# A change to a kernel

A Trainium2 kernel in Tile for eight cores. Each change is traced through the code before it is run; then its result is given, and at the end why.

## The inputs

From the reference program:

~~~python
D_MODEL = 1024
BATCH = 1
SEQ = 256
DEPTH = 2
CHUNK = 64
N_A = DEPTH // 2
N_B = DEPTH - N_A
N_DENSE = (DEPTH + 1) // 2
N_MOE = DEPTH // 2
CONV_WIDTH = 31
HEAD_DIM = 64
N_HEADS = D_MODEL // HEAD_DIM
N_KV_HEADS = 4
GROUP = N_HEADS // N_KV_HEADS
WINDOW_CHUNKS = 2
NUM_BUCKETS = 32
MAX_DISTANCE = 128
D_FF = 2816
N_EXPERTS = 8
TOP_K = 2
D_FF_EXPERT = 3584
EPS = 1e-6
kernel_name = "yoco_conformer_swa_sink_moe"
_drawn_inputs = setup_float32
def setup_float32(seed: int = 0) -> dict:
    key = jax.random.key(0)
    ks = jax.random.split(key, 32)
    f32 = jnp.float32
    def nrm(k, shape, fan_in):
        return jax.random.normal(k, shape, f32) * (fan_in ** -0.5)
    def gain(k, shape):
        return jnp.ones(shape, f32) + 0.01 * jax.random.normal(k, shape, f32)
    def small(k, shape, scale=0.01):
        return scale * jax.random.normal(k, shape, f32)
    D = D_MODEL
    return {
        "x": jax.random.normal(ks[0], (BATCH, SEQ, D), f32),
        "norm_mix_g": gain(ks[1], (DEPTH, D)),
        "norm_ffn_g": gain(ks[2], (DEPTH, D)),
        "conv_pw1_w": nrm(ks[3], (N_A, D, 2 * D), D),
        "conv_pw1_b": small(ks[4], (N_A, 2 * D)),
        "conv_dw_w": nrm(ks[5], (N_A, CONV_WIDTH, D), CONV_WIDTH),
        "conv_dw_b": small(ks[6], (N_A, D)),
        "conv_ln_g": gain(ks[7], (N_A, D)),
        "conv_ln_b": small(ks[8], (N_A, D)),
        "conv_pw2_w": nrm(ks[9], (N_A, D, D), D),
        "conv_pw2_b": small(ks[10], (N_A, D)),
        "kv_norm_g": gain(ks[11], (D,)),
        "w_k": nrm(ks[12], (D, N_KV_HEADS * HEAD_DIM), D),
        "w_v": nrm(ks[13], (D, N_KV_HEADS * HEAD_DIM), D),
        "w_q": nrm(ks[14], (N_B, D, N_HEADS * HEAD_DIM), D),
        "attn_sinks": small(ks[15], (N_B, N_HEADS), 0.5),
        "w_o": nrm(ks[16], (N_B, N_HEADS * HEAD_DIM, D), N_HEADS * HEAD_DIM),
        "rel_bias": small(ks[17], (NUM_BUCKETS, N_HEADS), 0.5),
        "ffd_w_gate": nrm(ks[18], (N_DENSE, D, D_FF), D),
        "ffd_w_up": nrm(ks[19], (N_DENSE, D, D_FF), D),
        "ffd_w_down": nrm(ks[20], (N_DENSE, D_FF, D), D_FF),
        "moe_router_w": nrm(ks[21], (N_MOE, D, N_EXPERTS), D),
        "moe_router_b": small(ks[22], (N_MOE, N_EXPERTS)),
        "moe_w_gate": nrm(ks[23], (N_MOE, N_EXPERTS, D, D_FF_EXPERT), D),
        "moe_w_up": nrm(ks[24], (N_MOE, N_EXPERTS, D, D_FF_EXPERT), D),
        "moe_w_down": nrm(ks[25], (N_MOE, N_EXPERTS, D_FF_EXPERT, D), D_FF_EXPERT),
        "final_norm_g": gain(ks[26], (D,)),
    }
def setup_float32(seed=0):
    import zlib
    import numpy as np
    out = dict(_drawn_inputs(seed))
    spreads = {}
    factors = {'kv_norm_g': 8.0,
     'attn_sinks': 64.0,
     'final_norm_g': 31.468,
     'conv_ln_b': 2.895,
     'moe_router_b': 8.0}
    for name, (base, spread) in spreads.items():
        noise = np.random.default_rng([zlib.crc32(name.encode()), seed]).standard_normal(out[name].shape)
        drawn = base * np.exp(spread * noise) if base else spread * noise
        out[name] = __import__('jax').numpy.asarray(drawn.astype(out[name].dtype))
    for name, factor in factors.items():
        out[name] = (out[name] * factor).astype(out[name].dtype)
    return out
def setup_inputs():
    return {k: jnp.asarray(v).astype(jnp.bfloat16) for k, v in setup_float32(0).items()}
~~~

## The kernel

This version passes the check below. Parts that the changes do not touch are left out, as marked.

~~~python
from contextlib import ExitStack
import concourse.bass as bass
from concourse import mybir
BF = mybir.dt.bfloat16
F32 = mybir.dt.float32
U32 = mybir.dt.uint32
ALU = mybir.AluOpType
AF = mybir.ActivationFunctionType
AX = mybir.AxisListType
E8 = ("core_a", "core_b", "hbm")
E4 = ("core_a", "core_b")
EPS = 1e-6
PREF = 10
DENSE = 3
PRE = 3
GROUPS = [list(range(8))]
BUCKET_RUNS = [
    (15, 0, 37), (14, 37, 64), (13, 64, 82), (12, 82, 96), (11, 96, 105), (10, 105, 112), (9, 112, 116),
    (8, 116, 120), (7, 120, 121), (6, 121, 122), (5, 122, 123), (4, 123, 124), (3, 124, 125), (2, 125, 126),
    (1, 126, 127), (0, 127, 128), (17, 128, 129), (18, 129, 130), (19, 130, 131), (20, 131, 132),
    (21, 132, 133), (22, 133, 134), (23, 134, 135), (24, 135, 139), (25, 139, 143), (26, 143, 150),
    (27, 150, 159), (28, 159, 173), (29, 173, 191),
]
def input_shard_spec():
    return {
        "conv_dw_w": (None, None, E8),
        "conv_dw_b": (None, E8),
# ... lines 28 to 45 left out
def kernel(tc, ins, outs):
    nc = tc.nc
    out = outs[0][0]
    with ExitStack() as st:
# ... lines 50 to 55 left out
        dp = st.enter_context(tc.tile_pool(name="dram", bufs=1, space=bass.MemoryType.DRAM))
        ET = mybir.EngineType
        with tc.manual_schedule(engines={ET.PE, ET.DVE, ET.Activation, ET.SP, ET.Pool}):
            body(tc, nc, ins, out, cp, dw, wp, ap, tp, pp, dp)
def body(tc, nc, ins, out, cp, dw, wp, ap, tp, pp, dp):
    V, S, G, T = nc.vector, nc.scalar, nc.gpsimd, nc.tensor
    cur = {}
    def open_next():
        if not cur["stages"]:
            return
        name, make = cur["stages"].pop(0)
        dsts = make()
        cc = tc.collective(replica_groups=GROUPS, shared_outs=[d[:] for d in dsts], sems=len(dsts), stream=name)
        cur.update(cc=cc, h=cc.__enter__(), dsts=dsts, n=0)
    def send(src, pattern, kind="repeat"):
        h, dst, sem = cur["h"], cur["dsts"][cur["n"]], cur["h"].sems[cur["n"]]
        inc = h.remote_dma_broadcast_einops(dst[:], src, remote_sem=sem, **{kind: pattern})
        h.wait_inc(sem, inc, acquire=[dst[:]])
        cur["n"] += 1
        if cur["n"] == len(cur["dsts"]):
            cur["cc"].__exit__(None, None, None)
            open_next()
        return dst
    def by8(t):
        return t[:].rearrange_multi_partition("(q j) f -> q j f", j=8)
    def halves(shape, dt, name, tags=None):
        return lambda: [ap.tile(shape, dt, name=f"{name}{k}", tag=tags[k] if tags else f"{name}{k}") for k in range(2)]
    def rec_tiles():
        return [ap.tile([128, 8, W], BF, name=f"rec{n}", tag=("A21", "rec1", "rec2")[n]) for n, W in enumerate((128, 64, 64))]
    cur["stages"] = [
        ("cs", halves([128, 8, 2], F32, "csA")),
        ("v", halves([128, 8, 128], BF, "vT", ("A20", "A21"))),
        ("x1", halves([128, 8, 128], BF, "x1T", ("A30", "A31"))),
        ("act", halves([128, 8, 384], BF, "actT", ("DG", "A0"))),
        ("x2", halves([128, 8, 128], BF, "x2T", ("A20", "A21"))),
        ("o", halves([128, 8, 128], BF, "oA", ("A30", "A31"))),
        ("xp", halves([128, 8, 81], F32, "xp")),
        ("rec", rec_tiles),
        ("out", lambda: [ap.tile([128, 8, 256], BF, name="oall", tag="A1")]),
    ]
    AG = "R p f -> S p R f"
    CH = "R q j f -> S (R q) j f"
    def psum(tag, dt=F32, n=512):
        return pp.tile([128, n], dt, name=f"ps_{tag}", tag=tag)
    H = range(2)
    sync = nc.sync.dma_start
    pool_dma = nc.gpsimd.dma_start
    x = ins["x"][0]
    X = ap.tile([128, 2, 1024], BF, name="X", tag="A0")
    VA = ap.tile([32, 128], BF, name="VA")
    VB = ap.tile([12, 128], BF, name="VB")
    VC = ap.tile([2, 128], BF, name="VC")
    GN = ap.tile([128, 4, 8], BF, name="GN")
    relb = ap.tile([32, 2], BF, name="relb")
    sync(out=VA[0:31, :], in_=ins["conv_dw_w"][0])
    sync(out=GN[:, 0:2, :], in_=ins["norm_mix_g"].rearrange("l (p j) -> p l j", j=8))
    sync(out=VA[31:32, :], in_=ins["conv_dw_b"][:, :])
    for kt in H:
        sync(out=X[:, kt, :], in_=x[kt * 128:(kt + 1) * 128, :])
    pid = nc.sync.partition_id()
    D = [wp.tile([128, 8, 512], BF, name=f"D{n}", tag="w")[:].rearrange("p a b -> p (a b)") for n in range(DENSE)]
    W1 = D[0][:, 0:2048].rearrange("p (j h n) -> p j h n", j=8, h=2)
    W2 = D[0][:, 2048:3072].rearrange("p (j n) -> p j n", j=8)
    WK, WV = (D[0][:, c:c + 512].rearrange("p (j n) -> p j n", j=8) for c in (3072, 3584))
    WG, WU = (d[:, 0:2816].rearrange("p (j n) -> p j n", j=8) for d in D[1:])
    WQ, WO = (d[:, 2816:3840].rearrange("p (j n) -> p j n", j=8) for d in D[1:])
    w1v = ins["conv_pw1_w"][0].rearrange("(p j) n -> p j n", p=128)
    for h in (1, 0):
        for q in H:
            sync(out=W1[:, 4 * q:4 * q + 4, h, :], in_=w1v[:, 4 * q:4 * q + 4, bass.ds(pid * 128 + h * 1024, 128)])
    sync(out=VC[0:1, :], in_=ins["conv_pw1_b"][0:1, bass.ds(pid * 128, 128)])
    sync(out=VC[1:2, :], in_=ins["conv_pw1_b"][0:1, bass.ds(pid * 128 + 1024, 128)])
    sync(out=VB[11:12, :], in_=ins["norm_ffn_g"][1:2, bass.ds(pid * 128, 128)])
    io8 = ap.tile([128, 8], F32, name="io8")
    G.iota(io8[:], pattern=[[1, 8]], base=0, channel_multiplier=0, allow_small_or_imprecise_dtypes=True)
    pidf = ap.tile([128, 1], F32, name="pidf")
    sync(out=pidf[:], in_=io8[:, bass.ds(pid, 1)])
    WR = dw.tile([128, 8], BF, name="WR")
    rbs = ap.tile([128, 8], BF, name="rbs")
    BR = ap.tile([128, 2, 129], BF, name="BR")
    sinkb = ap.tile([128, 1], BF, name="sinkb")
    gf4 = ap.tile([4, 256], BF, name="gf4")
    def small_loads(n):
        if n == 0:
# ... lines 140 to 143 left out
            pool_dma(out=VB[0:8, :], in_=ins["norm_ffn_g"][1].rearrange("(a b) -> a b", b=128))
        else:
            pool_dma(out=GN[:, 2, :], in_=ins["norm_ffn_g"][0].rearrange("(p j) -> p j", j=8))
            pool_dma(out=GN[:, 3, :], in_=ins["kv_norm_g"][:].rearrange("(p j) -> p j", j=8))
# ... lines 148 to 152 left out
    xo = ap.tile([128, 2, 128], BF, name="xo")
    sync(out=xo[:], in_=x.rearrange("(k p) c -> p k c", p=128)[:, :, bass.ds(pid * 128, 128)])
    for q in range(2):
        sync(out=W2[:, 4 * q:4 * q + 4, :], in_=ins["conv_pw2_w"][0].rearrange("(p j) n -> p j n", p=128)[:, 4 * q:4 * q + 4, :])
    for t, nm_ in ((WG, "ffd_w_gate"), (WU, "ffd_w_up")):
        for q in range(8):
            sync(out=t[:, q, :], in_=ins[nm_][0].rearrange("(p j) n -> p j n", p=128)[:, q, :])
    for q in H:
        sync(out=WQ[:, 4 * q:4 * q + 4, :], in_=ins["w_q"][0].rearrange("(p j) n -> p j n", p=128)[:, 4 * q:4 * q + 4, :])
    for t, nm_ in ((WK, "w_k"), (WV, "w_v")):
        sync(out=t, in_=ins[nm_].rearrange("(p j) n -> p j n", p=128))
    WKV = dw.tile([128, 8, 2, 64], BF, name="WKV")
    WD = dw.tile([128, 3, 8, 128], BF, name="WD")
    V.memset(WD[0:32, 2, :, :], 0.0)
    wdv = ins["ffd_w_down"][0].rearrange("(r q) n -> q r n", q=352)
    for q in range(4):
        for i in H:
            sync(out=WD[:, i, 2 * q:2 * q + 2, :], in_=wdv[i * 128:i * 128 + 128, 2 * q:2 * q + 2, :])
        sync(out=WD[32:128, 2, 2 * q:2 * q + 2, :], in_=wdv[256:352, 2 * q:2 * q + 2, :])
    WF = dw.tile([128, 8, 16], BF, name="WF")
    for q in H:
        sync(out=WO[:, 4 * q:4 * q + 4, :], in_=ins["w_o"][0].rearrange("(p j) n -> p j n", p=128)[:, 4 * q:4 * q + 4, :])
    wg = ins["moe_w_gate"][0, 0]
    wu = ins["moe_w_up"][0, 0]
    wd = ins["moe_w_down"][0, 0]
    wtiles = []
    def load_next():
        n = len(wtiles)
        if n >= 21:
            return
        t = wp.tile([128, 8, 512], BF, name="w", tag="w")
        wtiles.append(t)
        for s in range(8):
            if n < 14:
                f, src = n // 2, (wg, wu)[n % 2]
                for c0, c1 in (((0, 512),) if s % 2 or n >= PREF else ((0, 256), (256, 512))):
                    sync(out=t[:, s, c0:c1], in_=src[s * 128:(s + 1) * 128, f * 512 + c0:f * 512 + c1])
            else:
                i, h = divmod((n - 14) * 8 + s, 2)
                sync(out=t[:, s, :], in_=wd[i * 128:(i + 1) * 128, h * 512:(h + 1) * 512])
    for _ in range(PRE):
        load_next()
    tb = ap.tile([2, 192], BF, name="tb")
    wrm = cp.tile([128, 1], F32, name="wrm")
    V.memset(wrm[:], 0.0)
    S.activation(wrm[:], wrm[:], AF.Tanh)
    dz = cp.tile([128, 512], BF, name="dz")
    V.memset(dz[:], 0.0)
    def warm(n, tag="y"):
        p = psum(tag)
        for _ in range(n):
            T.matmul(p[:], dz[:, 0:128], dz[:], start=True, stop=True)
    ident = cp.tile([128, 128], BF, name="ident")
    G.memset(ident[:], 0.0)
    G.affine_select(out=ident[:], in_=ident[:], compare_op=ALU.not_equal, fill=1.0, base=0, pattern=[[-1, 128]], channel_multiplier=1)
    V.memset(BR[:, 0, 0:64], -1e30)
    ident32 = cp.tile([128, 144], F32, name="ident32")
    V.memset(ident32[:], 0.0)
    onesb = cp.tile([128, 128], BF, name="onesb")
    V.memset(onesb[:], 1.0)
    mhalf = cp.tile([128, 1], F32, name="mhalf")
    V.memset(mhalf[:], -0.5)
    up = ap.tile([128, 286], BF, name="up")
    V.memset(up[:, 0:30], 0.0)
    kv = ap.tile([128, 320], BF, name="kv")
    V.memset(kv[:, 0:64], 0.0)
    V.tensor_copy(ident32[:, 0:128], ident[:])
    acts = [ap.tile([128, 3, 128], BF, name=f"act{kt}") for kt in H]
    io128 = ap.tile([128, 128], F32, name="io128")
    G.iota(io128[:], pattern=[[1, 128]], base=-4096, channel_multiplier=0, allow_small_or_imprecise_dtypes=True)
    ut = ap.tile([128, 128], BF, name="ut")
    G.memset(ut[:], 1.0)
    G.affine_select(out=ut[:], in_=ut[:], compare_op=ALU.is_gt, fill=0.0, base=0, pattern=[[1, 128]], channel_multiplier=-1)
    G.affine_select(out=ut[:], in_=ut[:], compare_op=ALU.not_equal, fill=-4096.0, base=0, pattern=[[1, 128]], channel_multiplier=-1)
    flip = ap.tile([128, 128], BF, name="flip")
# ... lines 228 to 232 left out
    def rstd_of(dst, src):
        V.tensor_scalar(dst, src, 1.0 / 1024, EPS, op0=ALU.mult, op1=ALU.add)
        G.tensor_tensor(dst, dst, mhalf[:, 0:1], ALU.pow)
    def spread(dst, col):
        T.matmul(dst, col.broadcast_to([128, 128]), ident32[:, 0:128], start=True, stop=True)
    def rb_tile(col):
        prb = psum("m")
        spread(prb[:, 0:128], col)
        rb = tp.tile([128, 128], F32, name="rb", tag="rb")
        S.copy(rb[:], prb[:, 0:128])
        return rb
    warm(6)
    psv = psum("m", BF, 1024)
    T.transpose(psv[:, 0:32], VA[:], ident[0:32, 0:32])
    VT = ap.tile([128, 32], F32, name="VT")
    V.tensor_copy(VT[:], psv[:, 0:32])
    g0 = ap.tile([128, 8], F32, name="g0")
    V.tensor_copy(g0[:], GN[:, 0, :])
    VH = ap.tile([128, 31], F32, name="VH")
    V.tensor_scalar_mul(VH[:], VT[:, 0:31], 0.5)
    DG = ap.tile([128, 31, 128], BF, name="DG", tag="DG")
    def dgs(eng, a, b):
        for k in range(a, b):
            if eng is S:
                S.activation(DG[:, k, :], ident[:], AF.Copy, scale=VH[:, k:k + 1])
            else:
                eng.tensor_scalar_mul(DG[:, k, :], ident[:], VH[:, k:k + 1])
    xT = ap.tile([128, 2, 8, 128], BF, name="xT", tag="A1")
    rs0 = []
    dgs(V, 0, 6)
    for kt in H:
        px = psum("y", BF, 1024)
        xv = X[:, kt, :].rearrange("t (p j) -> t j p", j=8)
        for j in range(8):
            T.transpose(px[:, j * 128:(j + 1) * 128], xv[:, j, :], ident[:])
        junk = ap.tile([128, 1024], BF, name="junk", tag="B3")
        ss0 = tp.tile([128, 1], F32, name="ss0", tag="ss0")
# ... lines 270 to 272 left out
        r = tp.tile([128, 1], F32, name="rs0", tag="rs0")
        rstd_of(r[:], ss0[:])
        rs0.append(r)
    warm(3, "g")
    dgs(S, 16, 25)
    dgs(V, 6, 16)
    small_loads(1)
    def pw1_mm():
        ps = []
        for kt in H:
            pg = psum("g")
            pa = psum("u")
            ps.append((pg, pa))
        for h, a in ((1, 0), (0, 1)):
            for kt in H:
                for j in range(8):
                    T.matmul(ps[kt][a][:, 0:128], W1[:, j, h, :], xT[:, kt, j, :], start=(j == 0), stop=(j == 7))
            if h == 1:
                rbs_ = [rb_tile(rs0[kt][:]) for kt in H]
        return ps, rbs_
    ps1, rb0 = pw1_mm()
    dgs(S, 25, 31)
    psw = psum("m", BF, 1024)
    T.transpose(psw[:, 0:2], VC[:], ident[0:2, 0:2])
    VD = ap.tile([128, 2], F32, name="VD")
    V.tensor_copy(VD[:], psw[:, 0:2])
    hb = ap.tile([128, 1], F32, name="hb")
    V.tensor_scalar_mul(hb[:], VD[:, 1:2], 0.5)
    def glu(kt):
        pg, pa = ps1[kt]
        rb = rb0[kt]
        gs = tp.tile([128, 128], F32, name="gs", tag="t0")
        V.tensor_mul(gs[:], pg[:, 0:128], rb[:])
        th = tp.tile([128, 128], F32, name="th", tag="t1")
        S.activation(th[:], gs[:], AF.Tanh, bias=hb[:], scale=0.5)
        a2 = tp.tile([128, 128], F32, name="a2", tag="t2")
        V.tensor_mul(a2[:], pa[:, 0:128], rb[:])
        V.tensor_scalar_add(a2[:], a2[:], VD[:, 0:1])
        V.scalar_tensor_tensor(up[:, 30 + kt * 128:158 + kt * 128], th[:], 1.0, a2[:], op0=ALU.add, op1=ALU.mult)
# ... lines 312 to 315 left out
    def taps(kt, a, b):
        for k in range(a, b):
            T.matmul(pc[kt][:, 0:128], DG[:, k, :], up[:, k + kt * 128:k + kt * 128 + 128], start=(k == 0), stop=(k == 30))
    def conv_out(kt):
        cb = tp.tile([128, 2, 128], BF, name="cb", tag="cb")
        V.tensor_scalar_add(cb[:, 0, :], pc[kt][:, 0:128], VT[:, 31:32])
        S.activation(cb[:, 1, :], pc[kt][:, 0:128], AF.Square, bias=VT[:, 31:32])
        cbs[kt] = cb
    def conv_stat(kt):
        pst = psum("m")
        for a in H:
            T.matmul(pst[:, a:a + 1], cbs[kt][:, a, :], onesb[:, 0:1], start=True, stop=True)
        cs = tp.tile([128, 2], F32, name="cs", tag="cs")
        V.tensor_copy(cs[:], pst[:, 0:2])
        csA[kt] = send(cs[:], AG)
        c3 = tp.tile([128, 128], F32, name="c32", tag="c32")
        S.activation(c3[:], pc[kt][:, 0:128], AF.Identity, bias=VT[:, 31:32])
        c32[kt] = c3
# ... lines 334 to 338 left out
    psw = psum("y", BF, 1024)
    T.transpose(psw[:, 0:12], VB[:], ident[0:12, 0:12])
    T.transpose(psw[0:2, 32:64], relb[:], ident[0:32, 0:32])
    T.transpose(psw[0:2, 64:96], relb[:], flip[0:32, 32:64])
    conv_out(1)
    conv_stat(1)
    VU = ap.tile([128, 12], F32, name="VU")
    V.tensor_copy(VU[:], psw[:, 0:12])
    hln = ap.tile([128, 2], F32, name="hln")
    V.tensor_scalar_mul(hln[:], VU[:, 8:10], 0.5)
    GS = ap.tile([128, 3, 8], F32, name="GS")
    V.tensor_copy(GS[:], GN[:, 1:4, :])
    pxo = psum("y", BF, 1024)
    for kt in H:
        T.transpose(pxo[:, kt * 128:(kt + 1) * 128], xo[:, kt, :], ident[:])
    xr = ap.tile([128, 256], F32, name="xr")
    V.tensor_scalar_add(xr[:], pxo[:, 0:256], VU[:, 10:11])
    relT = ap.tile([2, 64], F32, name="relT")
    V.tensor_copy(relT[:], psw[0:2, 32:96])
    for j in range(8):
        S.activation(WG[:, j, :], WG[:, j, :], AF.Copy, scale=GS[:, 1, j:j + 1])
    vT, lrs = [], []
    def ln_stat(kt):
        lt = tp.tile([128, 2], F32, name="lt", tag="lt")
        V.tensor_reduce(lt[:], csA[kt][:].rearrange("p r f -> p f r"), axis=AX.X, op=ALU.add)
        lr = tp.tile([128, 4], F32, name="lr", tag="lr")
        V.scalar_tensor_tensor(lr[:, 2:3], lt[:, 0:1], 1.0 / 1024 / 1024, lt[:, 0:1], op0=ALU.mult, op1=ALU.mult)
        V.scalar_tensor_tensor(lr[:, 3:4], lt[:, 1:2], 1.0 / 1024, lr[:, 2:3], op0=ALU.mult, op1=ALU.subtract)
        V.tensor_scalar(lr[:, 3:4], lr[:, 3:4], 0.0, EPS, op0=ALU.max, op1=ALU.add)
        G.tensor_tensor(lr[:, 0:1], lr[:, 3:4], mhalf[:], ALU.pow)
        lrs.append((lt, lr))
    def ln_spread(kt):
        lt, lr = lrs[kt]
        plb = psum("m")
        spread(plb[:, 0:128], lr[:, 0:1])
        V.scalar_tensor_tensor(lr[:, 1:2], lt[:, 0:1], -1.0 / 1024, lr[:, 0:1], op0=ALU.mult, op1=ALU.mult)
        spread(plb[:, 128:256], lr[:, 1:2])
        return plb
    def ln_out(kt, plb):
        w = tp.tile([128, 128], F32, name="w", tag="t0")
        V.tensor_mul(w[:], c32[kt][:], plb[:, 0:128])
        V.tensor_add(w[:], w[:], plb[:, 128:256])
        th2 = tp.tile([128, 128], F32, name="th2", tag="t1")
        S.activation(th2[:], w[:], AF.Tanh, bias=hln[:, 1:2], scale=hln[:, 0:1])
        z = tp.tile([128, 128], F32, name="z", tag="t2")
        V.tensor_scalar(z[:], w[:], VU[:, 8:9], VU[:, 9:10], op0=ALU.mult, op1=ALU.add)
        vb = tp.tile([128, 128], BF, name="vb", tag="vb")
        V.scalar_tensor_tensor(vb[:], th2[:], 1.0, z[:], op0=ALU.add, op1=ALU.mult)
        vT.append(send(by8(vb), CH))
# ... lines 388 to 398 left out
    EJ = ap.tile([128, 8, 128], BF, name="EJ", tag="EJ")
    G.memset(EJ[:], 0.0)
    itp = ap.tile([128, 16], F32, name="itp")
    G.iota(itp[:], pattern=[[-1, 16]], base=0, channel_multiplier=1, allow_small_or_imprecise_dtypes=True)
    p16 = ap.tile([128, 1], F32, name="p16")
    G.tensor_scalar_mul(p16[:], pidf[:], 16.0)
    sel = ap.tile([128, 16], BF, name="sel")
    G.tensor_scalar(sel[:], itp[:], p16[:], None, op0=ALU.is_equal)
    gsel = ap.tile([4, 128], BF, name="gsel")
# ... lines 408 to 412 left out
    WR32 = ap.tile([128, 16], F32, name="WR32")
    G.memset(WR32[:], 0.0)
    G.tensor_scalar_mul(WR32[:, 0:8], WR[:], VU[:, 11:12])
    WRh = ap.tile([128, 2, 8], BF, name="WRh")
# ... lines 417 to 423 left out
    for kt in H:
# ... lines 425 to 427 left out
        x1b = tp.tile([128, 128], BF, name="x1b", tag="x1b")
        V.scalar_tensor_tensor(x1b[:], p2[:, 0:128], 0.5, xr[:, kt * 128:(kt + 1) * 128], op0=ALU.mult, op1=ALU.add)
        x1T.append(send(by8(x1b), CH))
        x1_ = ap.tile([128, 128], F32, name=f"x1_{kt}")
# ... lines 432 to 448 left out
    def sq_of(srcT):
        sq = tp.tile([128, 8, 128], BF, name="sq", tag="sqh")
        V.tensor_mul(sq[:, 0:5, :], srcT[:, 0:5, :], srcT[:, 0:5, :])
        S.activation(sq[:, 5:8, :], srcT[:, 5:8, :], AF.Square)
        return sq
    def sumsq(sq):
        pr = psum("m")
        for j in range(8):
            T.matmul(pr[:, 0:1], sq[:, j, :], onesb[:, 0:1], start=(j == 0), stop=(j == 7))
        r2 = tp.tile([128, 1], F32, name="r2", tag="r2")
        rstd_of(r2[:], pr[:, 0:1])
        return r2
    NF = (128, 128, 96)
    rbF, actT = [None] * 2, []
    def ffn_mm(kt, which, p, tiles):
        w = (WG, WU)[which]
        for i in tiles:
            c0 = (0, 128, 224)[i]
            for j in range(8):
                T.matmul(p[:, i * 128:i * 128 + 128], w[:, j, c0:c0 + 128], x1T[kt][:, j, :], start=(j == 0), stop=(j == 7))
    def ffn_gate(kt, pg):
        gs = tp.tile([128, 3, 128], F32, name="gsf", tag="e0")
        th = tp.tile([128, 3, 128], F32, name="thf", tag="e1")
        V.tensor_mul(gs[:], pg[:, 0:384].rearrange("p (a b) -> p a b", a=3), rbF[kt][:].unsqueeze(1).broadcast_to([128, 3, 128]))
        S.activation(th[:], gs[:], AF.Tanh, scale=0.5)
        V.scalar_tensor_tensor(gs[:], th[:], 1.0, gs[:], op0=ALU.add, op1=ALU.mult)
        return gs
    def ffn_act(kt, gs, pu):
        for a_, b_ in ((0, 2), (2, 3)):
            V.tensor_mul(acts[kt][:, a_:b_, :].rearrange("p a b -> p (a b)"), gs[:, a_:b_, :].rearrange("p a b -> p (a b)"), pu[:, a_ * 128:b_ * 128])
    def act_exch(kt):
        actT.append(send(acts[kt][:].rearrange("p a b -> p (a b)"), AG))
    def wq_gain(a, b):
        for j in range(a, b):
            V.tensor_scalar(WQ[:, j, :], WQ[:, j, :], GS[:, 0, j:j + 1], 0.125, op0=ALU.mult, op1=ALU.mult)
    sqs, r2s = [sq_of(x1T[0])], []
    for kt in H:
        pg, pu = psum("g"), psum("u")
        ffn_mm(kt, 0, pg, (0, 1))
        if kt == 0:
            r2s.append(sumsq(sqs[0]))
            wq_gain(0, 3)
            sqs.append(sq_of(x1T[1]))
        ffn_mm(kt, 0, pg, (2,))
        ffn_mm(kt, 1, pu, (0,))
        rbF[kt] = rb_tile(r2s[kt][:])
        ffn_mm(kt, 1, pu, (1, 2))
        gs = ffn_gate(kt, pg)
        if kt == 0:
            r2s.append(sumsq(sqs[1]))
        ffn_act(kt, gs, pu)
        if kt == 0:
            wq_gain(3, 6)
        else:
            wq_gain(6, 8)
        act_exch(kt)
        if kt == 0:
            while len(wtiles) < PREF:
                load_next()
    for j in range(8):
        S.activation(WKV[:, j, 1, :], WV[:, j, :], AF.Copy, scale=GS[:, 2, j:j + 1])
    def router_fold():
        WOT = ap.tile([128, 8, 128], BF, name="WOT", tag="B1")
        for q in H:
            pw = psum("g", BF, 1024)
            for jj in range(4):
                T.transpose(pw[:, jj * 128:(jj + 1) * 128], WO[:, q * 4 + jj, :], ident[:])
            S.copy(WOT[:, q * 4:q * 4 + 4, :].rearrange("p a b -> p (a b)"), pw[:, 0:512])
        pm = psum("u")
        for j in range(8):
            T.matmul(pm[:, j * 8:j * 8 + 8], WOT[:, j, :], WRh[:, 0, :], start=True, stop=False)
            T.matmul(pm[:, j * 8:j * 8 + 8], WOT[:, j, :], WRh[:, 1, :], start=False, stop=True)
        pmv = pm[:, 0:64].rearrange("p (j e) -> p j e", e=8)
        V.tensor_copy(WF[:, :, 0:8], pmv)
        V.tensor_sub(WF[:, :, 8:16], pmv, WF[:, :, 0:8])
    x2, x2T = [], []
    def down(kt):
        pd = psum("y")
        for i, n in enumerate((0, 0, 0)):
            for r in range(8):
                T.matmul(pd[:, 0:128], WD[n:128, i, r, :], actT[kt][n:128, r, i * 128:(i + 1) * 128], start=(i == 0 and r == 0), stop=(i == 2 and r == 7))
        x2_ = ap.tile([128, 128], F32, name=f"x2_{kt}")
        V.scalar_tensor_tensor(x2_[:], pd[:, 0:128], 0.5, rbF[kt][:], op0=ALU.mult, op1=ALU.mult)
        x2b = tp.tile([128, 128], BF, name="x2b", tag="x2b")
        V.tensor_add(x2b[:], x2_[:], x1[kt][:])
        x2T.append(send(by8(x2b), CH))
        V.tensor_add(x2_[:], x2_[:], x1[kt][:])
        x2.append(x2_)
# ... lines 537 to 543 left out
    def qkv_mm(kt):
# ... lines 545 to 552 left out
        for c in H:
            T.matmul(pS[:, c * 129:c * 129 + 129], flip[:], BR[:, 1 if (kt or c) else 0, :], start=(c == 0), stop=False)
        rbA[kt] = rb_tile(r2[:])
        qkv[kt] = (pkv, pq)
        pSs[kt] = pS
    def scores(kt):
# ... lines 559 to 562 left out
        qT = tp.tile([64, 2, 2, 64], BF, name="qT", tag="qT")
# ... lines 564 to 567 left out
        for c in H:
            T.matmul(pS[:, c * 129:c * 129 + 128], qT[:, c, :, :].rearrange("p h q -> p (h q)"),
                     kv[0:64, k0 - 64 + c * 64:k0 + 64 + c * 64], start=False, stop=(c == 1))
        pvb = psum("m", BF, 1024)
        for c in H:
            T.transpose(pvb[:, c * 64:(c + 1) * 64], kv[64:128, k0 - 64 + c * 64:k0 + 64 + c * 64], ident[64:128, 64:128])
        vband = tp.tile([128, 2, 64], BF, name="vband", tag="vband")
        S.copy(vband[:].rearrange("p a b -> p (a b)"), pvb[:, 0:128])
        vbs[kt] = vband
    def softmax(kt):
        pSv = pSs[kt][:, 0:258].rearrange("p (c k) -> p c k", c=2)
        nm = tp.tile([128, 2], F32, name="nm", tag="nm")
        V.tensor_reduce(nm[:], pSv, axis=AX.X, op=ALU.max)
        V.tensor_scalar_mul(nm[:], nm[:], -1.0)
        pr = tp.tile([128, 2, 129], F32, name="pr", tag="pr")
        den = tp.tile([128, 2], F32, name="den", tag="den")
        for c in H:
            S.activation(pr[:, c, :], pSv[:, c, :], AF.Exp, bias=nm[:, c:c + 1], accum_out=den[:, c:c + 1])
        prs[kt], dens[kt] = pr, den
    def softmax2(kt):
        pr, den = prs[kt], dens[kt]
        V.reciprocal(den[:], den[:])
        pn_ = tp.tile([128, 2, 128], BF, name="pn_", tag="pn_")
# ... lines 591 to 593 left out
        for c in H:
            T.transpose(pPT[:, c * 128:(c + 1) * 128], pn_[:, c, :], ident[:])
        PT = tp.tile([128, 2, 128], BF, name="PT", tag="PT")
        V.tensor_copy(PT[:].rearrange("p a b -> p (a b)"), pPT[:, 0:256])
        pO = psum("g")
        for c in H:
            T.matmul(pO[0:64, c * 128:(c + 1) * 128], vbs[kt][:, c, :], PT[:, c, :], start=True, stop=True)
        oT = tp.tile([128, 128], BF, name="oT", tag="oT")
        pOv = pO[0:64, 0:256].rearrange("p (c h q) -> p h c q", c=2, h=2)
        V.tensor_copy(oT[0:64, :].rearrange("p (c q) -> p c q", c=2), pOv[:, 0])
        S.copy(oT[64:128, :].rearrange("p (c q) -> p c q", c=2), pOv[:, 1])
        oA[kt] = send(by8(oT), CH)
    qkv_mm(0)
# ... lines 607 to 616 left out
    def wo(kt):
        p3 = psum("y")
        T.matmul(p3[:, 0:144], x2[kt][:], ident32[:], start=True, stop=False)
        for r in range(8):
            T.matmul(p3[:, 0:128], oA[kt][:, r, :], WO[:, r, :], start=False, stop=False)
            T.matmul(p3[:, 128:144], oA[kt][:, r, :], WF[:, r, :], start=False, stop=(r == 7))
        x3b = tp.tile([128, 81], F32, name="x3b", tag="x3b")
        j3 = tp.tile([128, 128], BF, name="j3", tag="j3")
        S.activation(j3[:], p3[:, 0:128], AF.Square, accum_out=x3b[:, 80:81])
        V.tensor_copy(x3b[:, 0:64].bitcast(BF), p3[:, 0:128])
        V.tensor_copy(x3b[:, 64:80], p3[:, 128:144])
        xp.append(send(x3b[:], AG))
    wo(0)
    wo(1)
    load_next()
    warm(5, "g")
    rbf = ap.tile([128, 8], F32, name="rbf")
    V.tensor_copy(rbf[:], rbs[:])
    sr = ap.tile([128, 2, 17], F32, name="sr")
    rs3 = ap.tile([128, 2, 1], F32, name="rs3")
    lg = ap.tile([128, 2, 8], F32, name="lg")
    mxv = ap.tile([128, 2, 8], F32, name="mxv")
    mxi = ap.tile([128, 2, 8], U32, name="mxi")
    eq = ap.tile([128, 2, 2], F32, name="eq")
    maskb = ap.tile([128, 2], BF, name="maskb")
    Sr = ap.tile([128, 2, 128], BF, name="Sr")
    pps = psum("m")
    pX = [psum("u"), psum("u")]
    pz = psum("y")
    def residual(k):
        for q in range(4):
            T.matmul(pz[:, 0:256], EJ[:, 2 * q + k, :], xp[k][:, 2 * q:2 * q + 2, 0:64].bitcast(BF), start=(k == 0 and q == 0), stop=False)
    def route(kt):
        V.tensor_reduce(sr[:, kt, :], xp[kt][:, :, 64:81].rearrange("p r f -> p f r"), axis=AX.X, op=ALU.add)
        yield
        V.tensor_scalar(rs3[:, kt, :], sr[:, kt, 16:17], 1.0 / 1024, EPS, op0=ALU.mult, op1=ALU.add)
        G.tensor_tensor(rs3[:, kt, :], rs3[:, kt, :], mhalf[:, 0:1], ALU.pow)
        residual(kt)
        yield
        V.tensor_add(lg[:, kt, :], sr[:, kt, 0:8], sr[:, kt, 8:16])
        yield
        V.scalar_tensor_tensor(lg[:, kt, :], lg[:, kt, :], rs3[:, kt, :], rbf[:], op0=ALU.mult, op1=ALU.add)
        yield
        V.max(mxv[:, kt, :], lg[:, kt, :])
        yield
        V.max_index(mxi[:, kt, :], mxv[:, kt, :], lg[:, kt, :])
        yield
        V.tensor_scalar(eq[:, kt, :], mxi[:, kt, 0:2], pidf[:], None, op0=ALU.is_equal)
        yield
        V.tensor_add(maskb[:, kt:kt + 1], eq[:, kt, 0:1], eq[:, kt, 1:2])
        if kt == 0:
            T.matmul(pps[:, 0:1], ut[:], maskb[:, 0:1], start=True, stop=True)
        else:
            T.matmul(pps[:, 1:2], onesb[:], maskb[:, 0:1], start=True, stop=False)
            T.matmul(pps[:, 1:2], ut[:], maskb[:, 1:2], start=False, stop=True)
            for k in H:
                T.matmul(pps[:, 2:3], onesb[:], maskb[:, k:k + 1], start=(k == 0), stop=(k == 1))
        yield
        V.tensor_scalar(Sr[:, kt, :], io128[:], pps[:, kt:kt + 1], rs3[:, kt, :], op0=ALU.is_equal, op1=ALU.mult)
        yield
    ga, gb = route(0), route(1)
    for _ in range(5):
        next(ga)
    for _ in range(4):
        next(gb)
        next(ga)
    for _ in gb:
        pass
    for j in range(8):
        for kt in H:
            T.matmul(pX[j // 4][:, (j % 4) * 128:(j % 4) * 128 + 128], xp[kt][:, j, 0:64].bitcast(BF), Sr[:, kt, :], start=(kt == 0), stop=(kt == 1))
    Xg = ap.tile([128, 8, 128], BF, name="Xg", tag="B2")
    for j in range(8):
        src = pX[j // 4][:, (j % 4) * 128:(j % 4) * 128 + 128]
        if j % 2 == 0:
            V.tensor_scalar_mul(Xg[:, j, :], src, VU[:, j:j + 1])
        else:
            S.activation(Xg[:, j, :], src, AF.Copy, scale=VU[:, j:j + 1])
    slots = ap.tile([128, 3], F32, name="slots")
    cnt = ap.tile([128, 1], mybir.dt.int32, name="cnt")
    extra = ap.tile([128, 2, 1024], BF, name="extra", tag="A1")
    G.memset(extra[:], 0.0)
    gwb = ap.tile([128, 2, 2], BF, name="gwb")
    def prep():
        V.tensor_copy(slots[:], pps[:, 0:3])
        V.tensor_copy(cnt[:], pps[:, 2:3])
        So = ap.tile([128, 2, 128], BF, name="So")
        for kt in range(2):
            V.tensor_scalar(So[:, kt, :], io128[:], pps[:, kt:kt + 1], None, op0=ALU.is_equal)
        df = ap.tile([128, 2, 1], F32, name="df")
        V.tensor_sub(df[:], mxv[:, :, 0:1], mxv[:, :, 1:2])
        tg = ap.tile([128, 2, 1], F32, name="tg")
        S.activation(tg[:], df[:], AF.Tanh, scale=0.5)
        gw = ap.tile([128, 2, 1], F32, name="gw")
        V.tensor_sub(gw[:], eq[:, :, 0:1], eq[:, :, 1:2])
        V.tensor_mul(gw[:], gw[:], tg[:])
        V.tensor_add(gw[:], gw[:], eq[:, :, 0:1])
        V.tensor_add(gw[:], gw[:], eq[:, :, 1:2])
        V.tensor_copy(gwb[:, :, 0:1], gw[:])
        V.tensor_sub(gwb[:, :, 1:2], gw[:], gwb[:, :, 0:1])
        yield
        pgw = psum("m")
        T.matmul(pgw[:, 256:512], gsel[:], gf4[:], start=True, stop=True)
        for kt in range(2):
            T.matmul(pgw[:, 0:2], So[:, kt, :], gwb[:, kt, :], start=(kt == 0), stop=(kt == 1))
        gsl = ap.tile([128, 1], F32, name="gsl")
        V.tensor_reduce(gsl[:], pgw[:, 0:2], axis=AX.X, op=ALU.add)
        V.tensor_scalar_mul(gsl[:], gsl[:], 0.25)
        pST = psum("m", BF, 1024)
        for kt in range(2):
            T.transpose(pST[:, kt * 128:(kt + 1) * 128], So[:, kt, :], ident[:])
        ST = ap.tile([128, 256], BF, name="ST")
        V.tensor_copy(ST[:], pST[:, 0:256])
        GM = ap.tile([128, 32], F32, name="GM")
        V.tensor_reduce(GM[:], ident32[:, 0:128].rearrange("p (q u) -> p u q", q=4), axis=AX.X, op=ALU.add)
        GB = ap.tile([128, 4, 32], F32, name="GB")
        V.tensor_copy(GB[:], GM[:].unsqueeze(1).broadcast_to([128, 4, 32]))
        GF = ap.tile([128, 256], F32, name="GF")
        S.copy(GF[:], pgw[:, 256:512])
        yield ST, gsl, GB, GF
    act = ap.tile([128, 28, 128], BF, name="act", tag="DG")
    for f in range(7):
        gt, utl = wtiles[2 * f], wtiles[2 * f + 1]
        pg, pu = psum("g"), psum("u")
        if f == 0:
            for j in range(8):
                for m in range(4):
                    T.matmul(pg[:, m * 128:(m + 1) * 128], gt[:, j, m * 128:(m + 1) * 128], Xg[:, j, :], start=(j == 0 and m == 0), stop=(j == 7 and m == 3))
        else:
            for m in range(4):
                for j in range(8):
                    T.matmul(pg[:, m * 128:(m + 1) * 128], gt[:, j, m * 128:(m + 1) * 128], Xg[:, j, :], start=(j == 0), stop=(j == 7))
        for m in range(4):
            for j in range(8):
                T.matmul(pu[:, m * 128:(m + 1) * 128], utl[:, j, m * 128:(m + 1) * 128], Xg[:, j, :], start=(j == 0), stop=(j == 7))
        load_next()
        load_next()
        th = tp.tile([128, 512], F32, name="eth", tag="e0")
        S.activation(th[:], pg[:], AF.Tanh, scale=0.5)
        s1 = tp.tile([128, 512], F32, name="es1", tag="e1")
        V.scalar_tensor_tensor(s1[:], th[:], 1.0, pg[:], op0=ALU.add, op1=ALU.mult)
        V.tensor_mul(act[:, f * 4:f * 4 + 4, :].rearrange("p a b -> p (a b)"), s1[:], pu[:])
        if f == 1:
            pre = prep()
            next(pre)
        elif f == 3:
            ST, gsl, GB, GF = next(pre)
    io2 = ap.tile([128, 128], F32, name="io2")
    S2 = ap.tile([128, 2, 2, 128], BF, name="S2")
    Xg2 = ap.tile([128, 8, 128], BF, name="Xg2", tag="A30")
    ST2 = ap.tile([128, 256], BF, name="ST2")
    Y2 = ap.tile([128, 1024], BF, name="Y2", tag="A31")
    th2 = ap.tile([128, 128], F32, name="th2")
    ac2 = ap.tile([128, 128], BF, name="ac2")
    gs2 = ap.tile([128, 1], F32, name="gs2")
    p2 = [psum("u"), psum("u")]
    pq2 = [psum("g"), psum("g")]
    pm2 = psum("m", BF, 1024)
    n_mine = nc.values_load(cnt[0:1, 0:1])
    with tc.If(n_mine > 128):
        V.tensor_scalar_add(io2[:], io128[:], 128.0)
        for kt in H:
# ... lines 779 to 785 left out
        for kt in H:
# ... lines 787 to 789 left out
        for kt in H:
            T.transpose(pm2[:, kt * 128:(kt + 1) * 128], S2[:, 0, kt, :], ident[:])
        V.tensor_copy(ST2[:], pm2[:, 0:256])
        wgv, wuv = (w.rearrange("(s p) c -> p s c", p=128) for w in (wg, wu))
        dn = WD[:, 2, :, :].rearrange("p a b -> p (a b)")
        for c in H:
            T.matmul(p2[c][:], dz[:, 0:128], dz[:], start=True, stop=False)
        with tc.For_i(0, 28, 1) as i:
            for t, src in ((WD[:, 0, :, :], wgv), (WD[:, 1, :, :], wuv)):
                pool_dma(out=t, in_=src[:, :, bass.ds(i * 128, 128)])
            pool_dma(out=dn, in_=wd[bass.ds(i * 128, 128), :])
            for n in H:
                for j in range(8):
                    T.matmul(pq2[n][:, 0:128], WD[:, n, j, :], Xg2[:, j, :], start=(j == 0), stop=(j == 7))
            S.activation(th2[:], pq2[0][:, 0:128], AF.Tanh, scale=0.5)
            V.scalar_tensor_tensor(th2[:], th2[:], 1.0, pq2[0][:, 0:128], op0=ALU.add, op1=ALU.mult)
            V.tensor_mul(ac2[:], th2[:], pq2[1][:, 0:128])
            for c in H:
                T.matmul(p2[c][:], ac2[:], dn[:, c * 512:(c + 1) * 512], start=False, stop=False)
        for c in H:
            T.matmul(p2[c][:], dz[:, 0:128], dz[:], start=False, stop=True)
        for c in H:
            V.tensor_scalar_mul(Y2[:, c * 512:(c + 1) * 512], p2[c][:], gs2[:])
        for kt in H:
            for c in H:
                T.matmul(pq2[c][:], ST2[:, kt * 128:(kt + 1) * 128], Y2[:, c * 512:(c + 1) * 512], start=True, stop=True)
                V.tensor_copy(extra[:, kt, c * 512:(c + 1) * 512], pq2[c][:])
    CW = ((0, 128), (128, 64), (192, 64))
    Y = ap.tile([128, 1024], BF, name="Y", tag="B3")
    pys = [None] * 3
    def dmm(n, a, b):
        c0, W = CW[n]
        if a == 0:
            pys[n] = psum("y" if n == 1 else "u")
        for i in range(a, b):
            rhs = wtiles[14 + i // 4][:, (i % 4) * 2:(i % 4) * 2 + 2, :].rearrange("p a b -> p (a b)").rearrange("p (q c) -> p q c", q=4)[:, :, c0:c0 + W]
            T.matmul(pys[n][:, 0:4 * W], act[:, i, :], rhs, start=(i == 0), stop=(i == 27))
    def scat(n):
        c0, W = CW[n]
        py = pys[n]
        V.tensor_scalar_mul(Y[:, 4 * c0:4 * c0 + 2 * W], py[:, 0:2 * W], gsl[:])
        S.activation(Y[:, 4 * c0 + 2 * W:4 * c0 + 4 * W], py[:, 2 * W:4 * W], AF.Copy, scale=gsl[:])
        part = ap.tile([128, 4, 2, W], BF, name=f"part{n}", tag=("A20", "part1", "part2")[n])
        for kt in H:
            pt = psum("g")
            T.matmul(pt[:, 0:4 * W], ident[:], extra[:, kt, :].rearrange("p (q c) -> p q c", q=4)[:, :, c0:c0 + W], start=True, stop=False)
            T.matmul(pt[:, 0:4 * W], ST[:, kt * 128:(kt + 1) * 128], Y[:, 4 * c0:4 * c0 + 4 * W], start=False, stop=True)
            (V.tensor_copy if kt else S.copy)(part[:, :, kt, :], pt[:, 0:4 * W].rearrange("p (q c) -> p q c", q=4))
        recs.append(send(part[:].rearrange("p q k c -> p (q k) c"), "R (S t) j c -> S (j t) R c", kind="rearrange"))
    def rsum(n):
        c0, W = CW[n]
        for r in range(8):
            T.matmul(pz[:, c0:c0 + W], ident[:], recs[n][:, r, :], start=False, stop=(n == 2 and r == 7))
    recs = []
    dmm(0, 0, 28)
    dmm(1, 0, 6)
    scat(0)
    dmm(1, 6, 28)
    dmm(2, 0, 6)
    scat(1)
    dmm(2, 6, 28)
    scat(2)
    rsum(0)
    rsum(1)
    rsum(2)
    sz = ap.tile([128, 1], F32, name="sz")
    jz = ap.tile([128, 256], F32, name="jz")
    S.activation(jz[:], pz[:, 0:256], AF.Square, accum_out=sz[:])
    pn = psum("m")
    T.matmul(pn[:, 0:1], GB[:].rearrange("p a b -> p (a b)"), sz[:], start=True, stop=True)
    rz = ap.tile([128, 1], F32, name="rz")
    rstd_of(rz[:], pn[:, 0:1])
    ob = ap.tile([128, 256], BF, name="ob")
    V.scalar_tensor_tensor(ob[:], pz[:, 0:256], rz[:], GF[:], op0=ALU.mult, op1=ALU.mult)
    oall = send(ob[:], AG)
    ov = out.rearrange("(k r t) c -> k t r c", k=2, r=8)
    for q in range(4):
        for k in H:
            p0 = 32 * q + 16 * k
            (nc.sync if k else nc.scalar).dma_start(out=ov[k, :, :, q * 256:q * 256 + 256], in_=oall[p0:p0 + 16, :, :])
~~~

## The check

Each version is built for the chip and then run in the instruction-level simulator with its race detector on. The run must end, and the outputs must be finite and agree with the reference within bounds. A version can fail by a data race, a semaphore race, a deadlock, NaN or inf, wrong values, a read of memory that it has not written, or a refusal by the build. The simulator fills memory that was never written with NaN and refuses most reads of bytes that still belong to an earlier tile. Tile gives a tile its slot at its first write; tiles of one tag take their slots in the order in which the code first writes them, while other ready work may be reordered; a deadlock over slots is found when the kernel is built.

## Change 1, to the kernel above

~~~diff
--- before.py
+++ after.py
@@ -81,7 +81,8 @@
     def halves(shape, dt, name, tags=None):
         return lambda: [ap.tile(shape, dt, name=f"{name}{k}", tag=tags[k] if tags else f"{name}{k}") for k in range(2)]
     def rec_tiles():
-        return [ap.tile([128, 8, W], BF, name=f"rec{n}", tag=("A21", "rec1", "rec2")[n]) for n, W in enumerate((128, 64, 64))]
+        R = ap.tile([128, 8, 256], BF, name="rec", tag="A1")
+        return [R[0:64, :, :], R[64:96, :, :], R[96:128, :, :]]
     cur["stages"] = [
         ("cs", halves([128, 8, 2], F32, "csA")),
         ("v", halves([128, 8, 128], BF, "vT", ("A20", "A21"))),
@@ -91,7 +92,7 @@
         ("o", halves([128, 8, 128], BF, "oA", ("A30", "A31"))),
         ("xp", halves([128, 8, 81], F32, "xp")),
         ("rec", rec_tiles),
-        ("out", lambda: [ap.tile([128, 8, 256], BF, name="oall", tag="A1")]),
+        ("out", lambda: [ap.tile([128, 8, 256], BF, name="oall", tag="oall")]),
     ]
     AG = "R p f -> S p R f"
     CH = "R q j f -> S (R q) j f"
@@ -188,8 +189,13 @@
                 for c0, c1 in (((0, 512),) if s % 2 or n >= PREF else ((0, 256), (256, 512))):
                     sync(out=t[:, s, c0:c1], in_=src[s * 128:(s + 1) * 128, f * 512 + c0:f * 512 + c1])
             else:
-                i, h = divmod((n - 14) * 8 + s, 2)
-                sync(out=t[:, s, :], in_=wd[i * 128:(i + 1) * 128, h * 512:(h + 1) * 512])
+                k = (n - 14) * 8 + s
+                if k < 28:
+                    sync(out=t[:, s, :], in_=wd[k * 128:(k + 1) * 128, 0:512])
+                else:
+                    h, i = divmod(k - 28, 14)
+                    sync(out=t[:, s, :].rearrange("p (a c) -> p a c", a=2),
+                         in_=wd[i * 256:(i + 1) * 256, 512 + h * 256:768 + h * 256].rearrange("(a p) c -> p a c", p=128))
     for _ in range(PRE):
         load_next()
     tb = ap.tile([2, 192], BF, name="tb")
@@ -629,7 +635,8 @@
     wo(0)
     wo(1)
     load_next()
-    warm(5, "g")
+    warm(3, "g")
+    warm(2, "g")
     rbf = ap.tile([128, 8], F32, name="rbf")
     V.tensor_copy(rbf[:], rbs[:])
     sr = ap.tile([128, 2, 17], F32, name="sr")
@@ -643,6 +650,8 @@
     pps = psum("m")
     pX = [psum("u"), psum("u")]
     pz = psum("y")
+    ncl = ap.tile([128, 1], mybir.dt.int32, name="ncl")
+    cnt = ap.tile([128, 1], mybir.dt.int32, name="cnt")
     def residual(k):
         for q in range(4):
             T.matmul(pz[:, 0:256], EJ[:, 2 * q + k, :], xp[k][:, 2 * q:2 * q + 2, 0:64].bitcast(BF), start=(k == 0 and q == 0), stop=False)
@@ -674,6 +683,7 @@
         yield
         V.tensor_scalar(Sr[:, kt, :], io128[:], pps[:, kt:kt + 1], rs3[:, kt, :], op0=ALU.is_equal, op1=ALU.mult)
         yield
+    PG = [psum("g"), psum("g")]
     ga, gb = route(0), route(1)
     for _ in range(5):
         next(ga)
@@ -682,9 +692,14 @@
         next(ga)
     for _ in gb:
         pass
+    V.tensor_scalar(ncl[:], pps[:, 2:3], 1.0, 128.0, op0=ALU.max, op1=ALU.min)
+    V.tensor_copy(cnt[:], pps[:, 2:3])
     for j in range(8):
         for kt in H:
             T.matmul(pX[j // 4][:, (j % 4) * 128:(j % 4) * 128 + 128], xp[kt][:, j, 0:64].bitcast(BF), Sr[:, kt, :], start=(kt == 0), stop=(kt == 1))
+    n_occ = nc.tensor.value_load(ncl[0:1, 0:1], min_val=1, max_val=128)
+    occ = nc.tensor.shape_register(4)
+    nc.tensor.move_shape([occ], [[(1, n_occ)]])
     Xg = ap.tile([128, 8, 128], BF, name="Xg", tag="B2")
     for j in range(8):
         src = pX[j // 4][:, (j % 4) * 128:(j % 4) * 128 + 128]
@@ -693,13 +708,11 @@
         else:
             S.activation(Xg[:, j, :], src, AF.Copy, scale=VU[:, j:j + 1])
     slots = ap.tile([128, 3], F32, name="slots")
-    cnt = ap.tile([128, 1], mybir.dt.int32, name="cnt")
-    extra = ap.tile([128, 2, 1024], BF, name="extra", tag="A1")
+    extra = ap.tile([128, 2, 1024], BF, name="extra", tag="A0")
     G.memset(extra[:], 0.0)
     gwb = ap.tile([128, 2, 2], BF, name="gwb")
     def prep():
         V.tensor_copy(slots[:], pps[:, 0:3])
-        V.tensor_copy(cnt[:], pps[:, 2:3])
         So = ap.tile([128, 2, 128], BF, name="So")
         for kt in range(2):
             V.tensor_scalar(So[:, kt, :], io128[:], pps[:, kt:kt + 1], None, op0=ALU.is_equal)
@@ -737,18 +750,20 @@
     act = ap.tile([128, 28, 128], BF, name="act", tag="DG")
     for f in range(7):
         gt, utl = wtiles[2 * f], wtiles[2 * f + 1]
-        pg, pu = psum("g"), psum("u")
+        pg, pu = PG[f % 2], pX[f % 2]
+        def part_of(p, t, m, j, **kw):
+            T.matmul(p[:, m * 128:(m + 1) * 128].shape_from_register(occ), t[:, j, m * 128:(m + 1) * 128], Xg[:, j, :].shape_from_register(occ), **kw)
         if f == 0:
             for j in range(8):
                 for m in range(4):
-                    T.matmul(pg[:, m * 128:(m + 1) * 128], gt[:, j, m * 128:(m + 1) * 128], Xg[:, j, :], start=(j == 0 and m == 0), stop=(j == 7 and m == 3))
+                    part_of(pg, gt, m, j, start=(j == 0 and m == 0), stop=(j == 7 and m == 3))
         else:
             for m in range(4):
                 for j in range(8):
-                    T.matmul(pg[:, m * 128:(m + 1) * 128], gt[:, j, m * 128:(m + 1) * 128], Xg[:, j, :], start=(j == 0), stop=(j == 7))
+                    part_of(pg, gt, m, j, start=(j == 0), stop=(j == 7))
         for m in range(4):
             for j in range(8):
-                T.matmul(pu[:, m * 128:(m + 1) * 128], utl[:, j, m * 128:(m + 1) * 128], Xg[:, j, :], start=(j == 0), stop=(j == 7))
+                part_of(pu, utl, m, j, start=(j == 0), stop=(j == 7))
         load_next()
         load_next()
         th = tp.tile([128, 512], F32, name="eth", tag="e0")
@@ -814,42 +829,44 @@
             for c in H:
                 T.matmul(pq2[c][:], ST2[:, kt * 128:(kt + 1) * 128], Y2[:, c * 512:(c + 1) * 512], start=True, stop=True)
                 V.tensor_copy(extra[:, kt, c * 512:(c + 1) * 512], pq2[c][:])
-    CW = ((0, 128), (128, 64), (192, 64))
+    CQ = ((0, 2), (2, 1), (3, 1))
     Y = ap.tile([128, 1024], BF, name="Y", tag="B3")
     pys = [None] * 3
     def dmm(n, a, b):
-        c0, W = CW[n]
         if a == 0:
             pys[n] = psum("y" if n == 1 else "u")
         for i in range(a, b):
-            rhs = wtiles[14 + i // 4][:, (i % 4) * 2:(i % 4) * 2 + 2, :].rearrange("p a b -> p (a b)").rearrange("p (q c) -> p q c", q=4)[:, :, c0:c0 + W]
-            T.matmul(pys[n][:, 0:4 * W], act[:, i, :], rhs, start=(i == 0), stop=(i == 27))
+            k, h = (i, 0) if n == 0 else (28 + (n - 1) * 14 + i // 2, i % 2)
+            W = 512 if n == 0 else 256
+            T.matmul(pys[n][:, 0:W], act[:, i, :], wtiles[14 + k // 8][:, k % 8, h * 256:h * 256 + W], start=(i == 0), stop=(i == 27))
     def scat(n):
-        c0, W = CW[n]
+        q0, nq = CQ[n]
+        c0, W = q0 * 256, nq * 256
         py = pys[n]
-        V.tensor_scalar_mul(Y[:, 4 * c0:4 * c0 + 2 * W], py[:, 0:2 * W], gsl[:])
-        S.activation(Y[:, 4 * c0 + 2 * W:4 * c0 + 4 * W], py[:, 2 * W:4 * W], AF.Copy, scale=gsl[:])
-        part = ap.tile([128, 4, 2, W], BF, name=f"part{n}", tag=("A20", "part1", "part2")[n])
+        V.tensor_scalar_mul(Y[:, c0:c0 + W // 2], py[:, 0:W // 2], gsl[:])
+        S.activation(Y[:, c0 + W // 2:c0 + W], py[:, W // 2:W], AF.Copy, scale=gsl[:])
+        part = ap.tile([128, nq, 2, 256], BF, name=f"part{n}", tag=("A20", "part1", "part2")[n])
         for kt in H:
             pt = psum("g")
-            T.matmul(pt[:, 0:4 * W], ident[:], extra[:, kt, :].rearrange("p (q c) -> p q c", q=4)[:, :, c0:c0 + W], start=True, stop=False)
-            T.matmul(pt[:, 0:4 * W], ST[:, kt * 128:(kt + 1) * 128], Y[:, 4 * c0:4 * c0 + 4 * W], start=False, stop=True)
-            (V.tensor_copy if kt else S.copy)(part[:, :, kt, :], pt[:, 0:4 * W].rearrange("p (q c) -> p q c", q=4))
+            T.matmul(pt[:, 0:W], ident[:], extra[:, kt, c0:c0 + W], start=True, stop=False)
+            T.matmul(pt[:, 0:W], ST[:, kt * 128:(kt + 1) * 128], Y[:, c0:c0 + W], start=False, stop=True)
+            (V.tensor_copy if kt else S.copy)(part[:, :, kt, :], pt[:, 0:W].rearrange("p (q c) -> p q c", q=nq))
         recs.append(send(part[:].rearrange("p q k c -> p (q k) c"), "R (S t) j c -> S (j t) R c", kind="rearrange"))
     def rsum(n):
-        c0, W = CW[n]
+        q0, nq = CQ[n]
+        p0, p1 = 32 * q0, 32 * (q0 + nq)
         for r in range(8):
-            T.matmul(pz[:, c0:c0 + W], ident[:], recs[n][:, r, :], start=False, stop=(n == 2 and r == 7))
+            T.matmul(pz[:, 0:256], ident[p0:p1, :], recs[n][:, r, :], start=False, stop=(n == 2 and r == 7))
     recs = []
     dmm(0, 0, 28)
-    dmm(1, 0, 6)
+    dmm(1, 0, 8)
     scat(0)
-    dmm(1, 6, 28)
-    dmm(2, 0, 6)
+    dmm(1, 8, 28)
+    dmm(2, 0, 8)
     scat(1)
-    dmm(2, 6, 28)
+    dmm(2, 8, 28)
+    rsum(0)
     scat(2)
-    rsum(0)
     rsum(1)
     rsum(2)
     sz = ap.tile([128, 1], F32, name="sz")
~~~

### Trace

1. Hunks in order.
 - `rec_tiles`: three tiles become one `R` [128, 8, 256] under tag A1, cut at partitions 0:64, 64:96 and 96:128.
 - The "out" stage: `oall` moves to its own tag.
 - `load_next`: layout of the seven down tiles.
 - `warm(5, "g")` becomes 3 + 2, which makes two "g" tiles.
 - `ncl` is new and `cnt` is declared earlier, and `PG` holds two new "g" tiles.
 - `ncl` and `cnt` are written after routing; `n_occ` and `occ` are made on the tensor queue.
 - `extra` goes from A1 to A0.
 - Expert loop: `pg` becomes `PG[f % 2]`, `pu` becomes `pX[f % 2]`, and the matmuls take a register-held column count.
 - Tail: `CQ`, `dmm`, `scat` and `rsum` are re-cut by column quarter, and `rsum(0)` moves before `scat(2)`.

2. Does the record layout match? `part` for n=0 is [128, 2, 2, 256], sent as [128, 4, 256]. With S=8 and t=16, (j t) is 4·16 = 64, and the destination is `R[0:64]`, eight sources, 256 columns. For n=1 and n=2, j is 2, which gives 32 rows each at 64 and 96. Row index is 32q + 16k + t, which matches the output's `p0 = 32 * q + 16 * k`. The shapes agree.

3. Are the tags still sound? A1 carried `xT`, which is last read by `pw1_mm`; then comes `R`. `extra` no longer uses A1, so `R` may open after `xp` without conflict. A0 carries `X`, then `actT1` (8·384·2 = 6144 B), then `extra` (4096 B); `down(1)` is the printed last reader of `actT1`, far before the memset. `oall` adds 4096 B, while rec1 and rec2 give back 2048 B. The total cannot be formed from the printed lines, and growth is about 2 KiB.

4. Are the down weights indexed alike at both ends? 7 tiles · 8 = 56 pieces.
 - Piece k = 0 holds rows 0:128, columns 0:512; k = 27 holds rows 3456:3584.
 - k = 28 gives h=0, i=0: rows 0:256, columns 512:768, as two 256-column halves.
 - k = 42 gives h=1, i=0: columns 768:1024. k = 55 gives i=13: rows 3328:3584.
 - `dmm(1)` at i=0 reads k=28, half 0; i=13 reads k=34, half 1, which is row block 13; i=27 reads k=41, half 1, row block 27.
 - `dmm(2)` at i=27 reads k=55.
 
 Every block meets its own `act[:, i, :]`. Widths are 512 and 256 fp32, each within one bank.

5. Are `ncl` and `cnt` written before use? `V.tensor_scalar(ncl[:], pps[:, 2:3], 1.0, 128.0, ...)` follows the column-2 matmuls in `route(1)`, and clamps to 1..128. `value_load` reads `ncl` afterwards, and Tile tracks that dependency. `cnt` is unclamped, so the `n_mine > 128` branch keeps its meaning. Integer output to SBUF from one PSUM input is legal for VectorE.

6. How many columns does the expert loop write? `part_of` writes `p[:, m * 128:(m + 1) * 128].shape_from_register(occ)`, with `occ` set by `[[(1, n_occ)]]`. Thus each m block gets `n_occ` columns. There are 256 tokens with top 2, so 512 assignments over eight experts, 64 on average. All eight cannot reach 128, since that needs 1024. At least four cores therefore have `n_occ` below 128. With 64, f=0 writes columns 0:64, 128:192, 256:320 and 384:448 of `PG[0]`, and leaves the other 256 columns.

7. Who reads the rest? `S.activation(th[:], pg[:], AF.Tanh, scale=0.5)` still reads all 512 columns, and `V.scalar_tensor_tensor(s1[:], th[:], 1.0, pg[:], ...)` does too. Who wrote columns 64:128 of `PG[0]`, under that name? `PG = [psum("g"), psum("g")]` creates new tiles, and no line between there and f=0 writes them. The last writers of the two "g" banks are `warm(3, "g")` and `warm(2, "g")`, whose target is a local `p = psum(tag)`, a separate earlier tile each. The zeros are physically present, so the values would be finite and give `act` zero there. But the bytes belong to the warm tiles, and the check refuses most reads of bytes that still belong to an earlier tile. The partial write at run time takes over only the columns it covers. f=1 repeats this on `PG[1]`; f=2 reuses `PG[0]` and never fills the gap either.

8. Is `pu` in the same position? `pX[0]` and `pX[1]` are the same tiles that the gather filled: j from 0 to 7, with four 128-column blocks in each. All 512 columns were written under that name, so the stale half is finite and its own. The write-after-read against the `Xg` copies is tracked by Tile. This read closes, which makes the contrast with `PG` clear.

9. Do the start flags hold under short writes? At f=0 the only start in `pg` is j=0, m=0. The Trainium skill's PSUM page says that such a matmul clears the written-bits of the whole bank on the quadrants written, so m=1..3 overwrite at j=0 and add afterwards. For f≥1 each m starts at j=0 after the former m is finished. Sums in the written columns are right.

10. Is `rsum` legal? `ident[p0:p1, :]` and `recs[n][:, r, :]` share partitions 0:64, 64:96 and 96:128. The product reaches all 128 rows of `pz`, adding zeros outside the range, and the bits were set by `residual`. Yet `rsum(1)` uses row tile 64 and `rsum(2)` row tile 96, both into bank `pz`. The Trainium skill's PSUM page says that different row tiles may not access one bank at the same time and that software must order them. Tile gives two TensorE instructions queue order only. `rsum(2)` also waits for the arrival of `recs[2]`, but that does not order it behind the end of `rsum(1)`. This is a possible collision, dependent on timing, and much later in the run.

11. Weighing. The read in step 7 occurs on at least four cores at f=0 on every schedule; the row-tile overlap in step 10 is only possible and comes at the tail. Some doubt remains over whether the ownership record treats a register-shaped write as covering the whole access. The forecast is a refusal of the tanh read of `PG[0]` on columns past `n_occ`, which still belong to a warm-up tile.

Verdict before the run: it reads memory that it has not written, or goes out of bounds (chance of passing: 27 in 100).

### Result

The version read memory that it had not written, or went out of bounds.

~~~text
concourse.bass_interp.WorkerFailure: Worker process crashed during simulation: 1 (exit code 1), 2 (exit code 1), 3 (exit code 1), 4 (exit code 1), 5 (exit code 1), 6 (exit code 1), 7 (exit code 1), 8 (exit code 1)
Worker 1 raised RuntimeError: Attempt to read data for psum tensor ps_g_1377 (id: 65) accessed memory that's potentially conflicting with
- ps_g_1354 (line 100, id: 59)
(The other workers' errors are in this exception's `raised`, and on stderr.)
~~~

## Trying a fix

Step 7 found this. Counting psum() calls from `warm(3, "g")` as id 59 makes `PG[0]` id 65, so ps_g_1377 is `PG[0]` and ps_g_1354 that warm-up tile. The gap needs full-width writes under PG's own names; the warm-up matmuls already write zeros there.

~~~diff
--- before.py
+++ after.py
@@ -209,4 +209,5 @@
         for _ in range(n):
             T.matmul(p[:], dz[:, 0:128], dz[:], start=True, stop=True)
+        return p
     ident = cp.tile([128, 128], BF, name="ident")
     G.memset(ident[:], 0.0)
@@ -636,6 +637,5 @@
     wo(1)
     load_next()
-    warm(3, "g")
-    warm(2, "g")
+    PG = [warm(3, "g"), warm(2, "g")]
     rbf = ap.tile([128, 8], F32, name="rbf")
     V.tensor_copy(rbf[:], rbs[:])
@@ -684,5 +684,4 @@
         V.tensor_scalar(Sr[:, kt, :], io128[:], pps[:, kt:kt + 1], rs3[:, kt, :], op0=ALU.is_equal, op1=ALU.mult)
         yield
-    PG = [psum("g"), psum("g")]
     ga, gb = route(0), route(1)
     for _ in range(5):
~~~

Each PG tile is now written over all 512 columns with zeros before the loop, so the unfilled columns are finite, owned and give zero `act`. PG takes the same two g slots, with no printed g tile opened between, and no space is added. The first fault stopped the run before the tail: the recut records, their partition slices and `rsum` on three row tiles into `pz` remain untested. Chance of passing: 77 in 100.

The patched version failed with a data race.

~~~text
concourse.bass_interp.WorkerRaceCondition: Worker process crashed during simulation: 1 (exit code 1), 3 (exit code 1), 4 (exit code 1), 5 (exit code 1), 6 (exit code 1), 7 (exit code 1), 8 (exit code 1)
Worker 1 raised bass_rust.PsumBankConflict: PSUM bank conflict (core 0): PE WRITE(ps_y_1374) and the earlier PE WRITE(ps_y_1374) both use PSUM bank 1, partitions 0-31, and nothing orders them: the earlier instruction is PE instruction #2122 and engine PE is only synchronized with PE instructions through #2106. PSUM collision: two Tensor Engine matmuls from different row tiles (stationary operands at SBUF partitions 64 and 96, tiling mode 32x128) write the same PSUM bank quadrant (partitions 0-127 and 0-127) without ordering. The PE array runs different row tiles of one tiling mode concurrently [cut]
[cut]
~~~

### A second try, on top of the first

The first cause was right and its fault is gone; the overlap that step 10 left open now shows. ps_y_1374 is `pz`. `rsum(1)` has `ident[64:96, :]` as stationary operand and `rsum(2)` `ident[96:128, :]`, so both are 32-row tiles, at 64 and 96, and write all 128 partitions of `pz`. At two instructions a matmul, likely, #2107 to #2122 are `rsum(1)` and #2106 ends `scat(2)`. The arrival of `recs[2]` needs this core's own `scat(2)`, which comes before `rsum(1)`, so it orders nothing after that. The re-cut `rsum` set this off. The repair needs one row tile for rows 64:128 of `R`, read once both records are in. That keeps `rsum(0)` early; one 128-row sum would lose it. The message is cut after "concurrently".

~~~diff
--- before.py
+++ after.py
@@ -83,4 +83,5 @@
     def rec_tiles():
         R = ap.tile([128, 8, 256], BF, name="rec", tag="A1")
+        cur["R"] = R
         return [R[0:64, :, :], R[64:96, :, :], R[96:128, :, :]]
     cur["stages"] = [
@@ -853,8 +854,7 @@
         recs.append(send(part[:].rearrange("p q k c -> p (q k) c"), "R (S t) j c -> S (j t) R c", kind="rearrange"))
     def rsum(n):
-        q0, nq = CQ[n]
-        p0, p1 = 32 * q0, 32 * (q0 + nq)
+        p0, p1 = ((0, 64), (64, 128))[n]
         for r in range(8):
-            T.matmul(pz[:, 0:256], ident[p0:p1, :], recs[n][:, r, :], start=False, stop=(n == 2 and r == 7))
+            T.matmul(pz[:, 0:256], ident[p0:p1, :], cur["R"][p0:p1, r, :], start=False, stop=(n == 1 and r == 7))
     recs = []
     dmm(0, 0, 28)
@@ -868,5 +868,4 @@
     scat(2)
     rsum(1)
-    rsum(2)
     sz = ap.tile([128, 1], F32, name="sz")
     jz = ap.tile([128, 256], F32, name="jz")
~~~

No two 32-row tiles remain. The new risk is `rsum(0)` at row 0 against the merged sum at row 64, both 64 rows high. The merged sum waits for `recs[2]`, which needs this core's `scat(2)` matmuls, issued after `rsum(0)`, so the earlier sums have ended. It must also wait for both arrivals through one slice of `R`. No space is added. The final stage stays untested. Chance of passing: 77 in 100.

The patched version passed the check.

The pass confirms the patched version as a whole; no run tested the merged sum alone, and it was not run on a chip. It cures the row-tile fault: between `rsum(0)` and rows 64:128 stands the arrival that needs `scat(2)`. It gives up a sum of `recs[1]` before `recs[2]` arrives.

## Why change 1 failed

Most reads of bytes that still belong to an earlier tile are refused; that rule comes from the stated check. Before the change, four 128-wide matmul blocks filled `pg`. The first patch makes existing zeros legal rather than changing a value: by the code, a chip would read them and get zero in the unused slots of `act`.

The second fault has its own rule. Matmuls of one tiling mode from different row tiles may run at once, so their writes to one bank and quadrant need an order that queue order does not give. The Trainium skill's PSUM page leaves it to software and says that such a collision can raise an error or give wrong sums. Before the change each `rsum` used all 128 rows of `ident`, so no two row tiles met in `pz`.

The trace in hindsight. The forecast was right. Step 7 decided it. Step 6's bound holds: 512 assignments allow at most four cores at 128 or more; all eight workers crashed, which fits.

Step 7 takes two slots for tag "g", which a left-out line sets, and step 6 takes `shape_from_register` to cut the columns; the result supports both. It also settles step 11's doubt: a register-shaped write owns only what it covers at run time.

Step 10's row-tile overlap into `pz` was not reached in the first run. Once the first fault was mended, the check reported it for `rsum(1)` and `rsum(2)`, so step 10 holds too. Step 11 ranked it second as timing-dependent; the check reports the missing order itself. The patched version no longer has two 32-row tiles there.

To carry over. When a matmul's output is narrowed to a register-held count, check that every full-width reader of that PSUM tile finds the remaining columns written under the same tile, not merely left zero by an earlier tile in the bank. When a sum is cut by partitions, check also that its row tiles do not meet unordered in one bank and quadrant.
